# A change to a kernel

A Trainium2 kernel in raw Bass. Each change is traced through the code before it is run; then its result is given, and at the end why.

## The inputs

From the reference program:

~~~python
D_MODEL = 1024
BATCH = 1
SEQ = 512
DEPTH = 1
MIX_WIDTH = D_MODEL
ATTN_WIDTH = MIX_WIDTH // 2
POOL_WIDTH = MIX_WIDTH - ATTN_WIDTH
N_DIFF_HEADS = 4
DIFF_HEAD_DIM = ATTN_WIDTH // (2 * N_DIFF_HEADS)
DIFF_VALUE_DIM = 2 * DIFF_HEAD_DIM
ROT_DIM = DIFF_HEAD_DIM // 4
ROPE_THETA = 500000.0
Q_BLOCK = 128
POOL_WINDOWS = (2, 4, 8, 16)
N_POOL_GROUPS = len(POOL_WINDOWS)
POOL_GROUP_DIM = POOL_WIDTH // N_POOL_GROUPS
IN_COLS = 3 * ATTN_WIDTH + POOL_WIDTH
N_EXPERT_GROUPS = 4
EXPERTS_PER_GROUP = 8
N_EXPERTS = N_EXPERT_GROUPS * EXPERTS_PER_GROUP
TOP_K_IN_GROUP = 2
D_EXPERT = D_MODEL // 2
MOE_BLOCK = 128
RMS_EPS = 1e-6
N_MOD = 6
DEPTH_2 = 2
F32 = jnp.float32
GDN_HEADS = 6
GDN_DK = 64
GDN_DV = 64
GDN_CONV = 5
GDN_CHUNK = 64
GDN_QK_W = GDN_HEADS * GDN_DK
GDN_W = GDN_HEADS * GDN_DV
GDN_QKV_W = 2 * GDN_QK_W + GDN_W
MLA_HEADS = 6
MLA_NOPE = 64
MLA_ROPE = 32
MLA_V = 64
MLA_Q_RANK = 192
MLA_KV_RANK = 128
MLA_QBLOCK = 128
ROPE_THETA_2 = 10000.0
RWKV_HEADS = 4
def setup_inputs(seed=0):
    out = dict(first_inputs(seed))
    for name, value in second_inputs(seed + 1).items():
        if name != "x":
            out[name + "_2"] = value
    return out
def setup_inputs(seed=0):
    import zlib
    import numpy as np
    out = dict(_drawn_inputs(seed))
    spreads = {}
    factors = {'norm1_g': 8.0,
     'lambda_q1': 64.0,
     'lambda_k1': 7.563,
     'lambda_q2': 5.569,
     'lambda_k2': 8.0,
     'subln_g': 8.0,
     'pool_scale': 3.464,
     'norm2_g': 7.787,
     'b_router_group': 8.0,
     'b_router_expert': 8.0,
     'gdn_norm_g_2': 6.115,
     'mla_q_norm_g_2': 8.0,
     'mla_kv_norm_g_2': 8.0,
     'rwkv_w2_2': 3.186,
     'rwkv_a0_2': 3.741,
     'rwkv_k_k_2': 6.19,
     'rwkv_k_a_2': 5.74,
     'rwkv_ln_g_2': 6.559,
     'rwkv_ln_b_2': 7.101,
     'final_norm_g_2': 8.146}
    for name, (base, spread) in spreads.items():
        noise = np.random.default_rng([zlib.crc32(name.encode()), seed]).standard_normal(out[name].shape)
        drawn = base * np.exp(spread * noise) if base else spread * noise
        out[name] = jnp.asarray(drawn.astype(out[name].dtype))
    for name, factor in factors.items():
        out[name] = (out[name] * factor).astype(out[name].dtype)
    return out
~~~

## The kernel

This version passes the check below. Parts that the changes do not touch are left out, as marked.

~~~python
from contextlib import ExitStack
import numpy as np
import concourse.bass as bass
from concourse import mybir
F32 = mybir.dt.float32
I32 = mybir.dt.int32
U32 = mybir.dt.uint32
ALU = mybir.AluOpType
ACT = mybir.ActivationFunctionType
AX = mybir.AxisListType
P = 128
T = 512
D = 1024
KD = D // P
TT = T // P
UNIT = 4096
SLOTS = 6
EPS = 1e-6
HEADS, HD = 4, 64
N_EXP, FE = 32, 512
CAP = 64
HALF = D // 2
# ... lines 23 to 26 left out
POOL_W = (2, 4, 8, 16)
POOL_PAD = 8
P1 = {}
def _cols(table, spec):
    at = 0
# ... lines 32 to 45 left out
QK_M = NOPE + ROPE
# ... lines 47 to 60 left out
def take(eng, sem, value=1):
    eng.wait_ge(sem, value)
    eng.sem_clear(sem)
class Count:
    def __init__(self, eng, sem):
        self.eng, self.sem, self.n = eng, sem, 0
    def wait(self, more=1):
        self.n += more
        self.eng.wait_ge(self.sem, self.n)
    def clear(self):
        self.eng.sem_clear(self.sem)
        self.n = 0
class Chain:
    def __init__(self, eng, sem):
        self.eng, self.sem, self.n = eng, sem, 0
# ... lines 76 to 82 left out
    def wait(self):
        self.eng.wait_ge(self.sem, self.n)
# ... lines 85 to 89 left out
def build(nc, xT_d, par1, row1, cn, invcnt, w_ada, w_in, w_pool, w_out, w_rg, w_re, w_gate, w_up, w_down,
          w2, out):
    ctx = ExitStack()
    with ctx:
# ... lines 94 to 96 left out
        def sem(name):
            if name not in sems:
                sems[name] = ctx.enter_context(nc.semaphore(name))
            return sems[name]
# ... lines 101 to 122 left out
        hT = sb("hT", [P, KD, T])
# ... lines 124 to 131 left out
        work = arena[:, SLOTS * UNIT:SLOTS * UNIT + 13000]
        banks = ctx.enter_context(nc.psum_tensor("bank", [P, 8, 512], F32))
        bank = [banks[:, i, :] for i in range(8)]
        for_act = [sem(f"for_act{i}") for i in range(8)]
        for_dve = [sem(f"for_dve{i}") for i in range(8)]
        bank_free = [sem(f"bank_free{i}") for i in range(8)]
        slot_full = [sem(f"slot_full{i}") for i in range(SLOTS)]
        slot_free = [sem(f"slot_free{i}") for i in range(SLOTS)]
# ... lines 140 to 142 left out
        def par(name, i=0, n=1):
            a = P1[name][0] + i
            return p1[:, a:a + n]
# ... lines 146 to 148 left out
        class Area:
            def __init__(self, at=0, base=work, end=13000):
                self.at, self.base, self.end = at, base, end
            def __call__(self, *shape):
                n = int(np.prod(shape))
                ap = self.base[:, self.at:self.at + n]
                self.at += n
                assert self.at <= self.end, self.at
# ... lines 157 to 159 left out
                    ap = ap.rearrange("p (a b c) -> p a b c", a=shape[0], b=shape[1])
                if len(shape) == 4:
                    ap = ap.rearrange("p (a b c d) -> p a b c d", a=shape[0], b=shape[1], c=shape[2])
                return ap
# ... lines 164 to 169 stand in the diff
        rtmp = ar(2, T)
        ar.at = att0
        probs = ar(2, 2, T)
        wgt = ar(2, T)
# ... lines 174 to 184 stand in the diff
        w_router = sb("w_router", [P, KD, 36])
        stat = small[:, 32:48].rearrange("p (a b) -> p a b", a=2)
        subln = small[:, 24:25]
        rw = Area(att0)
# ... lines 189 to 195 left out
        am.at = 0
        X = [am(HALF) for _ in range(2)]
        XT = [am(4, 2, CAP) for _ in range(2)]
# ... lines 199 to 202 left out
        assert am.at <= 11000
        am.at = 11000
# ... lines 205 to 215 left out
        before = am(TT, N_EXP)
# ... lines 217 to 219 left out
        def ada_unit(n):
            return w_ada[0, :, n * 512:(n + 1) * 512].rearrange("(k p) n -> p k n", p=P)
        def in_unit(n):
            return w_in[0, :, n * 512:(n + 1) * 512].rearrange("(k p) n -> p k n", p=P)
        def out_unit(n):
            return w_out[0, :, n * 512:(n + 1) * 512].rearrange("(k p) n -> p k n", p=P)
        units = [ada_unit(n) for n in range(4)]
        ada_at, in_at = list(range(4)), []
# ... lines 228 to 234 stand in the diff
        assert N1 % SLOTS == 0
        def slot(n, k=8):
            return ring[:, n % SLOTS, :].rearrange("p (k n) -> p k n", k=k)
        w_in2, w_out2 = w2["w_in"], w2["w_out"]
# ... lines 239 to 241 left out
        a2.at += N_C2 % 2
        cosM, sinM = a2(T), a2(T)
        p2, row2 = a2(N_P2), a2(24)
        a2.at += a2.at % 2
        W0 = a2.at
# ... lines 247 to 336 left out
        def sp_second(sp):
            take(sp, sem("go_sp"))
            with sp.Fori(0, LAYERS) as l:
                def unit(n):
                    take(sp, slot_free[n % 2])
                    src, c, w = (w_in2, *UNITS2[n]) if n < 8 else (w_out2, 512 * (n - 8), 512)
                    src = src[bass.ds(l, 1), :, c:c + w].rearrange("a (k p) n -> p (a k) n", p=P)
                    sp.dma_start(slot2(n), src).then_inc(slot_full[n % 2], 16)
                unit(0)
                take(sp, sem("par_free"))
                sp.dma_start(p2, w2["par"][bass.ds(l, 1)].rearrange("a p n -> p (a n)")).then_inc(sem("par_full"), 16)
# ... lines 348 to 365 left out
            for k in range(KD):
                sp.wait_ge(sem("tiles_full"), k + 1)
                sp.dma_start(out_tiles[:, k, :], hT[:, k, :]).then_inc(sem("out_stored"), 16)
            sp.sem_clear(sem("tiles_full"))
            sp.wait_ge(sem("out_stored"), 16 * KD)
        def pe_second(pe, sumsq, add_lengths):
            def column(b, n, c, w, rows=None, tiles=False):
                lo = 0 if rows is None else rows
# ... lines 374 to 387 left out
            def norm_over_heads(i=0):
# ... lines 389 to 391 left out
                pe.matmul(bank[6 + j][:, :], blk, sq[:, j, :], start=True, stop=True).then_inc(for_act[6 + j], 1)
# ... lines 393 to 407 left out
            def gdn_chunks():
                t_full, y_full, v_full, uw_free = [[Count(pe, sem(f"{n}{d}")) for d in range(2)] for n in
                                                   ("g_t_full", "g_y_full", "g_v_full", "g_uw_free")]
                rk_full = [Count(pe, sem(f"g_rk_full{d}")) for d in range(2)]
                kk_free = Count(pe, sem("g_kk_free"))
                v_ch = Count(pe, sem("v_ch_full"))
                def values(i, b):
                    v_ch.wait()
                    to_tokens(b, g_v[i])
# ... lines 417 to 505 left out
            def gdn_recurrence():
                state, u_full = [[Count(pe, sem(f"{n}{d}")) for d in range(2)] for n in ("g_s_full", "g_u_full")]
# ... lines 508 to 853 left out
            def move(b, dst, src, func=ACT.Copy, **kw):
                take(act, for_act[b])
                chain(act.activation(dst, src, func, **kw))
                act.sem_inc(bank_free[b], 1)
# ... lines 858 to 905 left out
            def values(j, b):
                to_tokens(b, g_vtok[:, :, j * P:(j + 1) * P])
# ... lines 908 to 1200 left out
        def dve_second(dve, chain):
# ... lines 1202 to 1223 left out
            with dve.Fori(0, LAYERS) as l:
# ... lines 1225 to 1232 left out
                def shift(i, later):
                    to, at = (slice(0, T - 1), slice(1, T)) if later else (slice(1, T), slice(0, T - 1))
# ... lines 1235 to 1240 left out
                for i in range(9):
                    if i == 6:
                        take(dve, for_dve[2])
                        ab = bank[2][:, 0:96].rearrange("p (t c) -> p t c", t=TT)
                        bias = row2[:, 12:24].rearrange("p (o c) -> p o c", o=1).to_broadcast([P, TT, 12])
# ... lines 1246 to 1326 left out
                for n in range(NC_G):
                    if n > 0:
                        for d in range(2):
# ... lines 1330 to 1333 left out
                            dve.tensor_tensor(u, u, ws, ALU.subtract).then_inc(sem(f"g_u_full{d}"), 1)
# ... lines 1335 to 1356 left out
                z_done, x_full = Count(dve, sem("g_z_done")), Count(dve, sem("g_x_full"))
# ... lines 1358 to 1374 left out
                sw_full, func_full, km_full, k_done, bn_full, tok_full = [
                    Count(dve, sem(n)) for n in ("r_sw_full", "r_func_full", "r_km_full", "r_k_done", "r_bn_full", "r_tok_full")]
                t_done = [Count(dve, sem(f"g_t_done{d}")) for d in range(2)]
# ... lines 1378 to 1380 left out
                def decay_sums(ct, d):
                    SG, L, X = r_kr[:, ct, d, 0], r_kr[:, ct, d, 1], r_X[d]
# ... lines 1383 to 1392 left out
                def decayed(ct, d):
                    kt, rt, X = r_kr[:, ct, d, 0], r_kr[:, ct, d, 1], r_X[d]
# ... lines 1395 to 1449 left out
                ws_done, inc_done = [[Count(dve, sem(f"{n}{d}")) for d in range(2)] for n in ("g_ws_done", "g_inc_done")]
# ... lines 1451 to 1472 left out
                z_done, x_full = Count(dve, sem("g_z_done")), Count(dve, sem("g_x_full"))
# ... lines 1474 to 1540 left out
                for i in range(n + 1):
                    if i < n:
                        st = m_st[:, i % 4]
# ... lines 1544 to 1553 left out
                    if i >= 1:
                        j = (i - 1) % 4
                        st = m_st[:, j]
# ... lines 1557 to 1562 left out
                for m_ in range(8):
# ... lines 1564 to 1568 left out
                    if m_ % 4 == 3:
                        dve.sem_inc(slot_free[(8 + m_ // 4) % 2], 1)
# ... lines 1571 to 1582 left out
        def _(sp):
            sp.dma_start(xT[:], xT_d.rearrange("(k p) t -> p k t", p=P)).then_inc(sem("x_loaded"), 16)
            for n, u in enumerate(units):
                take(sp, slot_free[n % SLOTS])
                sp.dma_start(slot(n), u).then_inc(slot_full[n % SLOTS], 16)
            def expert_weights(e_j, e, ring_at):
                for i, (w, k) in enumerate(((w_gate, 8), (w_up, 8), (w_down, 4))):
                    take(sp, slot_free[ring_at + i])
                    src = w[0].rearrange("(i j) d n -> i j d n", j=1 if e_j is None else 2)
                    src = src[bass.ds(e, 1), 0 if e_j is None else e_j]
                    c = 1 if i < 2 else 2
                    src = src.rearrange("a (c p k) n -> p (a c) (k n)", c=c, p=P)
                    sp.dma_start(slot(ring_at + i, c), src).then_inc(slot_full[ring_at + i], 16)
# ... lines 1596 to 1605 left out
            for t in range(TT):
                sp.dma_start(y_tok[:, t], y_d[2 * t * P:2 * (t + 1) * P, :].rearrange("(p k) d -> p k d", k=2))\
                  .then_inc(slot_full[2 + t], 16)
# ... lines 1609 to 1611 left out
        def _(pool):
            for b in range(8):
                pool.sem_inc(bank_free[b], 1)
            for s in range(SLOTS):
                pool.sem_inc(slot_free[s], 1)
            for name in ("rs_free",):
                pool.sem_inc(sem(name), 1)
            for j in range(2):
                pool.sem_inc(sem(f"sg_free{j}"), 1)
# ... lines 1621 to 1639 stand in the diff
                pchain(pool.memset(X[j], 0.0))
            pool.wait_ge(sem("routed"), 1)
            for k in range(2):
                for t in range(TT):
# ... lines 1644 to 1655 left out
            def gather(j, block):
                take(pool, sem(f"x_free{j}"))
                pchain(pool.tensor_copy(cur[j], info_of(block)))
                pool.indirect_dma_start(
                    X[j], None, h_half, bass.IndirectOffsetOnAxis(ap=cur[j][:, 0:1].bitcast(U32), axis=0),
# ... lines 1661 to 1706 left out
        def _(pe):
            def add_lengths(total):
# ... lines 1709 to 1712 left out
                pe.matmul(bank[1][:, :], ones, sq[:, (KD - 1) % 2, :], start=False, stop=True).then_inc(for_act[1], 1)
            def sumsq(b, tiles, n0, mat=ones, rows=None):
                take(pe, bank_free[b])
                for i in range(tiles):
                    take(pe, sem(f"sq_full{(n0 + i) % 2}"))
                    r = P if rows is None else rows[i]
                    m = pe.matmul(bank[b][:, :], mat[0:r, :], sq[0:r, (n0 + i) % 2, :], start=(i == 0), stop=(i == tiles - 1))
                    if i < tiles - 1:
                        m.then_inc(sem(f"sq_free{(n0 + i) % 2}"), 1)
                m.then_inc(for_act[b], 1)
            pe.wait_ge(sem("params_loaded"), 16 * 3)
            pe.wait_ge(sem("silu_c"), 1)
            def mod_products(u):
# ... lines 1726 to 1728 left out
                for k in range(KD):
                    q = 32 * (k % 4)
                    mm = pe.matmul(bank[b][q:q + 32, :], small[:, k:k + 1].to_broadcast([P, 32]), slot(ada_at[u])[:, k, :],
                                   start=(k < 4), stop=(k >= 4))
                mm.then_inc(for_act[b], 1)
            def mod_columns(u):
# ... lines 1735 to 1737 left out
                for m in range(4):
                    col = 4 * (u % 4) + m
                    mm = pe.matmul(bank[7][:, col:col + 1], mod_rows[:, u % 2, m * P:(m + 1) * P], quarters, start=True, stop=True)
                if u % 4 == 3:
                    mm.then_inc(for_dve[7], 1)
            def mod_pair(n):
                for u in (4 + 2 * n, 5 + 2 * n):
                    mod_products(u)
                    if u > 4:
                        mod_columns(u - 1)
# ... lines 1748 to 1753 left out
            for n in range(2):
                s = in_at[n] % SLOTS
                take(pe, slot_full[s], 16)
                for m in range(4):
# ... lines 1758 to 1760 left out
                    for k in range(KD):
                        if n == 0 and m == 0:
                            pe.wait_ge(sem("h_ready"), k + 1)
                        mm = pe.matmul(bank[b][:, :], slot(s)[:, k, m * P:(m + 1) * P], hT[:, k, :],
                                       start=(k == 0), stop=(k == KD - 1))
                    mm.then_inc(for_act[b], 1)
                    if i > 0:
# ... lines 1768 to 1770 left out
                        pe.matmul(bank[4 + j % 2][:, :], const("rotA"), raw[:, j % 2, :], start=True,
                                  stop=True).then_inc(for_dve[4 + j % 2], 1)
                pe.wait_ge(sem("raw_ready"), n * 4 + 4)
                pe.sem_inc(slot_free[s], 1)
                mod_pair(n)
            take(pe, bank_free[5])
# ... lines 1777 to 1794 stand in the diff
                for k in range(KD):
                    mm = pe.matmul(bank[b][:, :], slot(s)[:, k, m * P:(m + 1) * P], hT[:, k, :],
# ... lines 1797 to 1802 stand in the diff
            steps = [(h, q) for h in range(HEADS) for q in range(TT)]
            def scores(i):
                h, q = steps[i]
                for c in range(2):
                    b = 2 * (i % 2) + c
                    take(pe, bank_free[b])
                    lo = c * HD
                    pe.matmul(bank[b][:, :], qkT[lo:lo + HD, h, q * P:(q + 1) * P], qkT[lo:lo + HD, 4 + h, :],
                              start=True, stop=True).then_inc(for_dve[b], 1)
            def weights(i):
                h, q = steps[i]
                take(pe, sem(f"wgt_full{i % 2}"))
                b = 4 + i % 2
                take(pe, bank_free[b])
                for kt in range(TT):
                    mm = pe.transpose(bank[b][:, kt * P:(kt + 1) * P], wgt[:, i % 2, kt * P:(kt + 1) * P], ident)
                mm.then_inc(for_act[b], 1)
            def values(i):
                h, q = steps[i]
                take(pe, sem(f"wT_full{i % 2}"))
                b = 6 + h % 2
                if q == 0:
                    take(pe, bank_free[b])
                for kt in range(TT):
                    mm = pe.matmul(bank[b][:, q * P:(q + 1) * P], v_tok[:, kt, h * P:(h + 1) * P],
                                   wTq[:, i % 2, kt * P:(kt + 1) * P], start=(kt == 0), stop=(kt == TT - 1))
                if q == TT - 1:
                    mm.then_inc(for_act[b], 1)
# ... lines 1831 to 1863 stand in the diff
            for k in range(KD):
                pe.wait_ge(sem("h_ready"), KD + k + 1)
                mm = pe.matmul(bank[0][0:36, :], w_router[:, k, :], hT[:, k, :], start=(k == 0), stop=(k == KD - 1))
            mm.then_inc(for_act[0], 1)
            def turn_h(t):
                for c in range(2):
                    b = 1 + c
                    take(pe, bank_free[b])
                    for k in range(4):
                        mm = pe.transpose(bank[b][:, k * P:(k + 1) * P], hT[:, 4 * c + k, t * P:(t + 1) * P], ident)
                    mm.then_inc(for_act[b], 1)
            turn_h(0)
            take(pe, bank_free[0])
            for t in range(TT):
                mm = pe.transpose(bank[0][:, t * 36:(t + 1) * 36], lgT[:, t * P:(t + 1) * P], ident[0:36, 0:36])
            mm.then_inc(for_dve[0], 1)
# ... lines 1880 to 1886 left out
            def turn_inputs(j):
                take(pe, sem(f"x_full{j}"))
                take(pe, bank_free[0])
                for k in range(4):
                    mm = pe.transpose(bank[0][:, k * P:(k + 1) * P], X[j][:, k:HALF:4], ident)
                mm.then_inc(for_dve[0], 1)
            def gate_up(j, ring_at):
                take(pe, sem(f"xt_full{j}"))
                for i, reader in ((0, for_act), (1, for_dve)):
# ... lines 1896 to 1898 left out
                    for k in range(KD):
                        for c in range(2):
                            mm = pe.matmul(bank[b][c * CAP:(c + 1) * CAP, 0:FE // 2], XT[j][:, k % 4, k // 4, :],
                                           slot(ring_at + i)[:, k, c * (FE // 2):(c + 1) * (FE // 2)], start=(k == 0),
                                           stop=(k == KD - 1))
                    mm.then_inc(reader[b], 1)
            def turn_hidden(j):
                take(pe, sem(f"hid_full{j}"))
                take(pe, bank_free[1])
                for f in range(2):
                    mm = pe.transpose(bank[1][:, f * P:(f + 1) * P], hid[:, j, f:FE // 2:2], ident)
                mm.then_inc(for_dve[1], 1)
            def down(j, ring_at):
# ... lines 1912 to 1914 left out
                for f in range(4):
                    for c in range(2):
                        mm = pe.matmul(bank[6 + j][c * CAP:(c + 1) * CAP, :], hidT[:, j, f % 2, f // 2, :],
                                       slot(ring_at + 2, 4)[:, f, c * HALF:(c + 1) * HALF], start=(f == 0), stop=(f == 3))
                mm.then_inc(for_act[6 + j], 1)
# ... lines 1920 to 1941 left out
            for d in range(KD + 1):
                b = d % 4
                if d < KD:
                    take(pe, bank_free[b])
                    for t in range(TT):
                        if d == 0:
                            pe.wait_ge(sem("y_summed"), t + 1)
                        mm = pe.transpose(bank[b][:, t * P:(t + 1) * P], y_tok[:, t, 0, d * P:(d + 1) * P], ident)
                    mm.then_inc(for_dve[b], 1)
# ... lines 1951 to 1959 left out
        def _(act):
# ... lines 1961 to 1964 left out
            act.dma_start(pool_w[:], w_pool[0].rearrange("g c d -> c g d")).then_inc(sem("pool_w_loaded"), 16)
# ... lines 1966 to 1968 left out
            act.activation(small[:, 0:8], par("c", 0, 8), ACT.Silu).then_inc(sem("silu_c"), 1)
            take(act, sem("args_full"))
            act.activation(small[:, 18:20], small[:, 16:18], ACT.Exp).then_inc(sem("func_full"), 1)
            def squares(src, tiles, n0=0):
                for i in range(tiles):
                    j = (n0 + i) % 2
                    take(act, sem(f"sq_free{j}"))
                    act.activation(sq[:, j, :], src(i), ACT.Square).then_inc(sem(f"sq_full{j}"), 1)
            def inverse_root(b, scale, last=1):
                take(act, for_act[b])
                chain(act.activation(rs[:], bank[b][:, :], ACT.Ln, bias=eps_col, scale=scale))
                act.sem_inc(bank_free[b], 1)
                act.sem_inc(sem(f"sq_free{last}"), 1)
                act.activation(rs[:], rs[:], ACT.Exp, scale=-0.5).then_inc(sem("rs_ready"), 1)
            def mod_moved(u):
                b = 6 * (u % 2)
                take(act, for_act[b])
                chain(act.activation(mod_rows[:, u % 2, :], bank[b][:, :], ACT.Copy))
                act.sem_inc(bank_free[b], 1)
                act.sem_inc(slot_free[ada_at[u] % SLOTS], 1)
                act.sem_inc(sem(f"wT_full{u % 2}"), 1)
# ... lines 1990 to 1992 left out
            for u in range(4):
                mod_moved(u)
            act.wait_ge(sem("mod_ready"), 1)
            for k in range(KD):
                act.wait_ge(sem("scaled"), k + 1)
                act.activation(hT[:, k, :], hT[:, k, :], ACT.Identity, bias=mod[:, k:k + 1]).then_inc(sem("h_ready"), 1)
            for i in range(8):
                b = 2 + i % 2
# ... lines 2001 to 2020 stand in the diff
                take(act, for_act[b])
# ... lines 2022 to 2040 stand in the diff
                take(act, for_act[b])
                act.sem_inc(sem(f"wgt_free{i % 2}"), 1)
                take(act, sem(f"wT_free{i % 2}"))
                chain(act.activation(wTq[:, i % 2, :], bank[b][:, :], ACT.Copy))
                act.sem_inc(bank_free[b], 1)
                act.sem_inc(sem(f"wT_full{i % 2}"), 1)
            def head_out(h):
                b = 6 + h % 2
                take(act, for_act[b])
# ... lines 2050 to 2064 stand in the diff
                    take(act, sem(f"sq_free{h % 2}"))
                    act.activation(sq[:, h % 2, :], mixT[:, h, :], ACT.Square).then_inc(sem(f"sq_full{h % 2}"), 1)
                if h > 0:
                    j = (h - 1) % 2
                    take(act, for_act[j])
                    chain(act.activation(rs_head(h - 1), bank[j][:, :], ACT.Ln, bias=eps_col, scale=1.0 / P))
                    act.sem_inc(bank_free[j], 1)
# ... lines 2072 to 2082 stand in the diff
                act.wait_ge(sem("x_mixed"), i + 1)
                take(act, sem(f"sq_free{i % 2}"))
                act.activation(sq[:, i % 2, :], xT[:, i, :], ACT.Square).then_inc(sem(f"sq_full{i % 2}"), 1)
            inverse_root(1, 1.0 / D)
            for k in range(KD):
                act.wait_ge(sem("scaled"), KD + k + 1)
                act.activation(hT[:, k, :], hT[:, k, :], ACT.Identity, bias=mod[:, 24 + k:25 + k]).then_inc(sem("h_ready"), 1)
            take(act, for_act[0])
            chain(act.activation(lgT, bank[0][0:36, :], ACT.Copy))
            act.sem_inc(bank_free[0], 1)
            for t in range(TT):
                if t == 2:
                    take(act, sem("args_full"))
                    act.activation(rt_exp, rt_arg, ACT.Exp).then_inc(sem("func_full"), 1)
                for c in range(2):
# ... lines 2098 to 2100 left out
                    chain(act.activation(halves, bank[b].rearrange("p (q c k) -> p q c k", c=2, k=4), ACT.Copy))
# ... lines 2102 to 2104 left out
            for k in range(2):
                chain(act.activation(hT[0:QK_M, 2 + k, :], hT[0:QK_M, 2 + k, :], ACT.Sin))
            act.wait_ge(sem("h_stored"), 16 * TT)
            def gated(j, ring_at):
# ... lines 2109 to 2112 left out
                act.sem_inc(slot_free[ring_at], 1)
                act.sem_inc(sem(f"sg_full{j}"), 1)
            def downed(j, ring_at):
# ... lines 2116 to 2119 left out
                act.sem_inc(slot_free[ring_at + 2], 1)
# ... lines 2121 to 2142 left out
            for k in range(KD):
                act.wait_ge(sem("x_moe"), k + 1)
                for j, kw in ((0, {}), (1, {"scale": par("final_g", k)})):
                    take(act, sem(f"sq_free{j}"))
                    act.activation(sq[:, j, :], xT[:, k, :], ACT.Square, **kw).then_inc(sem(f"sq_full{j}"), 1)
# ... lines 2148 to 2151 left out
            for r in (rs[:], rs_final):
                act.activation(r, r, ACT.Exp, scale=-0.5).then_inc(sem("rs_full"), 1)
            act_second(act, chain)
        @block.vector
        def _(dve):
# ... lines 2157 to 2161 left out
            dve.tensor_reduce(small[:, 16:18], lam_p, AX.X, ALU.add).then_inc(sem("args_full"), 1)
# ... lines 2163 to 2165 left out
            chain(dve.tensor_scalar(subln, par("subln_g"), 0.8, None, ALU.mult))
            def modulation(first, b):
                take(dve, for_dve[b])
                c0 = first
                chain(dve.tensor_tensor(mod[:, c0:c0 + 16], bank[b][:, 0:16], par("b_ada", c0, 16), ALU.add))
# ... lines 2171 to 2176 left out
            def normed(which, n):
                dve.wait_ge(sem("rs_ready"), n)
                for k in range(KD):
                    dve.scalar_tensor_tensor(hT[:, k, :], xT[:, k, :], gs[:, which, k:k + 1], rs[:],
                                             ALU.mult, ALU.mult).then_inc(sem("scaled"), 1)
            modulation(0, 7)
            gains(0, par("norm1_g", 0, 8))
            normed(0, 1)
            for i in range(8):
                b = 4 + i % 2
                dve.wait_ge(sem("raw_ready"), i + 1)
                chain(dve.tensor_tensor(qkT[:, i, :], raw[:, i % 2, :], const("cosA"), ALU.mult))
                take(dve, for_dve[b])
# ... lines 2190 to 2243 stand in the diff
                                               ALU.mult, ALU.add))
                dve.sem_inc(bank_free[4 + m % 4], 1)
                dve.sem_inc(sem("x_mixed"), 1)
                if m % 4 == 3:
                    dve.sem_inc(slot_free[(out_at + m // 4) % SLOTS], 1)
            normed(1, 6)
            take(dve, for_dve[0])
            bias = r1[:, 256:292].rearrange("p (a b) -> p a b", a=1).to_broadcast([P, TT, 36])
            chain(dve.tensor_tensor(lg, bank[0][:, 0:TT * 36].rearrange("p (a b) -> p a b", a=TT), bias, ALU.add))
            dve.sem_inc(bank_free[0], 1)
            iota = const("iota").rearrange("p (a b) -> p a b", a=1)
            def first_max(vals, n, hot, mx):
                chain(dve.tensor_reduce(mx, vals, AX.X, ALU.max))
# ... lines 2257 to 2259 left out
                chain(dve.tensor_reduce(rt_i, rt_t[:, :, 0:n], AX.X, ALU.min))
# ... lines 2261 to 2266 left out
            chain(dve.tensor_reduce(e_in, rt_big.rearrange("p t g e -> p t e g"), AX.X, ALU.add))
# ... lines 2268 to 2271 left out
            dve.tensor_tensor(rt_arg.rearrange("p (t n) -> p t n", t=TT)[:, :, 4:5], m_2, m_1, ALU.subtract).then_inc(sem("args_full"), 1)
# ... lines 2273 to 2350 left out
            def hidden(j, block, ring_at):
# ... lines 2352 to 2357 left out
                dve.sem_inc(slot_free[ring_at + 1], 1)
# ... lines 2359 to 2485 left out
def second_inputs(a, put):
# ... lines 2487 to 2491 left out
    par, row = [], []
# ... lines 2493 to 2530 left out
~~~

## The check

Each version is built for the chip and then run in the instruction-level simulator with its race detector on. The run must end, and the outputs must be finite and agree with the reference within bounds. A version can fail by a data race, a semaphore race, a deadlock, NaN or inf, wrong values, a read of memory that it has not written, or a refusal by the build. The simulator fills memory that was never written with NaN and refuses most reads of bytes that still belong to an earlier tile.

## Change 1, to the kernel above

~~~diff
--- before.py
+++ after.py
@@ -164,6 +164,7 @@
         ar = Area()
         qkT = ar(8, T)
         v_tok = ar(TT, 512)
+        u_at = ar.at
         u_pad = ar(4, T + 2 * POOL_PAD)
         att0 = ar.at
         raw = ar(2, T)
@@ -174,11 +175,12 @@
         wTq = ar(2, T)
         x_sum = probs[:, 0, 0, :]
         mod_rows = wTq
-        inv_c = work[:, 0:4 * T].rearrange("p (a b) -> p a b", a=4)
-        pool_a = work[:, 4 * T:4 * T + 2 * (T + 16)].rearrange("p (a b) -> p a b", a=2)
+        inv_c = probs.rearrange("p a c n -> p (a c) n")
         sq = sb("sq", [P, 2, T])
         rs = sb("rs", [P, T])
         gs = sb("gs", [P, 2, 8])
+        pool_a = [wgt.rearrange("p a b -> p (a b)")[:, 0:T + 16], sq[:].rearrange("p a b -> p (a b)")[:, 0:T + 16]]
+        probs3 = [probs[:, 0], probs[:, 1], work[:, u_at:u_at + 2 * T].rearrange("p (c n) -> p c n", c=2)]
         mixT = hT
         lgT = sq[0:36, 0, :]
         pool_w = sb("pool_w", [P, 4, P])
@@ -228,7 +230,7 @@
         for n in range(4):
             in_at.append(len(units))
             ada_at += [len(units) + 1, len(units) + 2]
-            units += [in_unit(n), ada_unit(4 + 2 * n), ada_unit(5 + 2 * n)]
+            units += [in_unit((0, 1, 3, 2)[n]), ada_unit(4 + 2 * n), ada_unit(5 + 2 * n)]
         units += [out_unit(n) for n in range(2)]
         out_at = len(units) - 2
         N1 = len(units)
@@ -1621,19 +1623,25 @@
                 pool.sem_inc(sem(f"x_free{j}"), 1)
                 pool.sem_inc(sem(f"yb_free{j}"), 1)
                 pool.sem_inc(sem(f"sq_free{j}"), 1)
-                pool.sem_inc(sem(f"probs_free{j}"), 1)
                 pool.sem_inc(sem(f"wgt_free{j}"), 1)
                 pool.sem_inc(sem(f"wT_free{j}"), 1)
             pool.memset(u_pad, 0.0).then_inc(sem("pad_zero"), 1)
-            pool.wait_ge(sem("scores_done"), 1)
+            pool.wait_ge(sem("qk_ready"), 8)
             for g in range(4):
                 pool.dma_start(inv_c[:, g, :], invcnt[g:g + 1, :].to_broadcast([P, T])).then_inc(sem("inv_loaded"), 16)
             pchain = Chain(pool, sem("pool_chain"))
-            pool.wait_ge(sem("pooled"), 1)
+            share = Count(pool, sem("probs_free1"))
+            for i in range(HEADS * TT):
+                second = probs3[i % 3][:, 1, :]
+                share.wait()
+                pchain(pool.tensor_scalar(second, second, stat[:, i % 2, 7:8], None, ALU.mult))
+                pool.sem_inc(sem("probs_full1"), 1)
+            share.clear()
+            pool.wait_ge(sem("mix_ready"), 1)
             pchain(pool.memset(info, NO_SLOT))
             pool.dma_start(slot_d.rearrange("r c -> (r c)").rearrange("(s n) -> s n", s=P), info.rearrange("p b c -> p (b c)")).then_inc(sem("slot_table"), 16)
             pool.wait_ge(sem("slot_table"), 16)
-            pool.wait_ge(sem("mix_ready"), 8)
+            pool.wait_ge(sem("mix_ready"), 4)
             add_squares(pool, pchain, x_sum)
             pool.wait_ge(sem("h_stored"), 16 * TT)
             for j in range(2):
@@ -1777,18 +1785,6 @@
             pe.matmul(bank[5][:, :], const("rotA"), raw[:, 1, :], start=True, stop=True).then_inc(for_dve[5], 1)
             s = in_at[2] % SLOTS
             take(pe, slot_full[s], 16)
-            for t in range(TT):
-                b = 2 + t % 2
-                take(pe, bank_free[b])
-                for k in range(KD):
-                    mm = pe.matmul(bank[b][:, :], hT[:, k, t * P:(t + 1) * P], slot(s)[:, k, :],
-                                   start=(k == 0), stop=(k == KD - 1))
-                mm.then_inc(for_act[b], 1)
-            pe.wait_ge(sem("v_ready"), TT)
-            pe.sem_inc(slot_free[s], 1)
-            mod_pair(2)
-            s = in_at[3] % SLOTS
-            take(pe, slot_full[s], 16)
             for m in range(4):
                 b = 2 + m % 2
                 take(pe, bank_free[b])
@@ -1797,6 +1793,25 @@
                                    start=(k == 0), stop=(k == KD - 1))
                 mm.then_inc(for_act[b], 1)
             pe.wait_ge(sem("u_ready"), 4)
+            pe.sem_inc(slot_free[s], 1)
+            mod_pair(2)
+            s = in_at[3] % SLOTS
+            take(pe, slot_full[s], 16)
+            for t in range(TT):
+                b = 2 + t % 2
+                take(pe, bank_free[b])
+                for k in range(KD):
+                    mm = pe.matmul(bank[b][:, :], hT[:, k, t * P:(t + 1) * P], slot(s)[:, k, :],
+                                   start=(k == 0), stop=(k == KD - 1))
+                mm.then_inc(for_act[b], 1)
+            pe.wait_ge(sem("pool_w_loaded"), 16)
+            for g in range(4):
+                b = 2 + g % 2
+                take(pe, bank_free[b])
+                pe.wait_ge(sem("pooled"), g + 1)
+                pe.matmul(bank[b][:, :], pool_w[:, g, :], u_pad[:, g, 0:T], start=True,
+                          stop=True).then_inc(for_act[b], 1)
+            pe.wait_ge(sem("v_ready"), TT)
             pe.sem_inc(slot_free[s], 1)
             mod_pair(3)
             mod_columns(11)
@@ -1831,33 +1846,35 @@
                 else:
                     mm.then_inc(sem(f"wT_free{i % 2}"), 1)
             pe.wait_ge(sem("qk_ready"), 8)
-            for i in range(len(steps) + 3):
+            for i in range(len(steps) + 5):
                 if i < len(steps):
                     scores(i)
-                if 2 <= i < len(steps) + 2:
-                    weights(i - 2)
-                if i >= 3:
-                    values(i - 3)
-            for h in range(HEADS):
-                sumsq(h % 2, 1, h)
-            pe.wait_ge(sem("pool_w_loaded"), 16)
-            for g in range(4):
-                b = 2 + g % 2
-                take(pe, bank_free[b])
-                pe.wait_ge(sem("pooled"), g + 1)
-                pe.matmul(bank[b][:, :], pool_w[:, g, :], u_pad[:, g, 0:T], start=True,
-                          stop=True).then_inc(for_act[b], 1)
-            pe.wait_ge(sem("mix_ready"), 8)
-            for i in range(KD):
-                s = (out_at + i // 4) % SLOTS
-                if i % 4 == 0:
-                    take(pe, slot_full[s], 16)
-                b = 4 + i % 4
-                take(pe, bank_free[b])
-                for k in range(KD):
-                    mm = pe.matmul(bank[b][:, :], slot(s)[:, k, (i % 4) * P:(i % 4 + 1) * P], mixT[:, k, :],
-                                   start=(k == 0), stop=(k == KD - 1))
-                mm.then_inc(for_dve[b], 1)
+                if i >= 5:
+                    values(i - 5)
+                if 3 <= i < len(steps) + 3:
+                    weights(i - 3)
+            def projected(i, lo, hi):
+                for n in range(lo, hi):
+                    k = (n + 4) % KD
+                    if i == 0 and n >= 4:
+                        pe.wait_ge(sem("mix_ready"), k + 1)
+                    mm = pe.matmul(bank[4 + i % 4][:, :], slot(out_at + i // 4)[:, k, (i % 4) * P:(i % 4 + 1) * P], mixT[:, k, :],
+                                   start=(n == 0), stop=(n == KD - 1))
+                return mm
+            pe.wait_ge(sem("u_ready"), 8)
+            take(pe, slot_full[out_at % SLOTS], 16)
+            for i in range(4):
+                take(pe, bank_free[4 + i])
+                projected(i, 0, 4)
+                if i < 2:
+                    for h in (2 * i, 2 * i + 1):
+                        sumsq(h % 2, 1, h)
+            for i in range(4):
+                projected(i, 4, KD).then_inc(for_dve[4 + i], 1)
+            take(pe, slot_full[(out_at + 1) % SLOTS], 16)
+            for i in range(4, KD):
+                take(pe, bank_free[i])
+                projected(i, 0, KD).then_inc(for_dve[i], 1)
             add_lengths(x_sum)
             pe.wait_ge(sem("router_loaded"), 32)
             take(pe, bank_free[0])
@@ -2001,20 +2018,12 @@
                 take(act, for_act[b])
                 if i >= 2:
                     act.wait_ge(sem("qk_ready"), i - 1)
-                chain(act.activation(raw[:, i % 2, :], bank[b][:, :], ACT.Copy))
+                chain(act.activation(raw[:, i % 2, :], bank[b][:, :], ACT.Copy, scale=HD ** -0.5 if i < HEADS else 1.0))
                 act.sem_inc(bank_free[b], 1)
                 act.sem_inc(sem("raw_ready"), 1)
                 if i % 4 == 3:
                     mod_moved(4 + i // 2 - 1)
                     mod_moved(5 + i // 2 - 1)
-            for t in range(TT):
-                b = 2 + t % 2
-                take(act, for_act[b])
-                chain(act.activation(v_tok[:, t, :], bank[b][:, :], ACT.Copy))
-                act.sem_inc(bank_free[b], 1)
-                act.sem_inc(sem("v_ready"), 1)
-            mod_moved(8)
-            mod_moved(9)
             act.wait_ge(sem("pad_zero"), 1)
             for m in range(4):
                 b = 2 + m % 2
@@ -2022,19 +2031,33 @@
                 chain(act.activation(u_pad[:, m, POOL_PAD:POOL_PAD + T], bank[b][:, :], ACT.Copy))
                 act.sem_inc(bank_free[b], 1)
                 act.sem_inc(sem("u_ready"), 1)
+            mod_moved(8)
+            mod_moved(9)
+            for t in range(TT):
+                b = 2 + t % 2
+                take(act, for_act[b])
+                chain(act.activation(v_tok[:, t, :], bank[b][:, :], ACT.Copy))
+                act.sem_inc(bank_free[b], 1)
+                act.sem_inc(sem("v_ready"), 1)
+            for g in range(4):
+                take(act, for_act[2 + g % 2])
+                chain(act.activation(mixT[:, 4 + g, :], bank[2 + g % 2][:, :], ACT.Copy, scale=par("pool_scale", g)))
+                act.sem_inc(bank_free[2 + g % 2], 1)
+                act.sem_inc(sem("u_ready"), 1)
             mod_moved(10)
             mod_moved(11)
             steps = [(h, q) for h in range(HEADS) for q in range(TT)]
+            mixed = Count(act, sem("probs_free0"))
             def exps(i):
-                take(act, sem(f"probs_free{i % 2}"))
+                if i >= 3:
+                    mixed.wait()
                 for c in range(2):
                     b = 2 * (i % 2) + c
                     take(act, sem(f"max_full{i % 2}{c}"))
-                    chain(act.activation(probs[:, i % 2, c, :], bank[b][:, :], ACT.Exp,
-                                         bias=stat[:, i % 2, c:c + 1], scale=HD ** -0.5,
+                    chain(act.activation(probs3[i % 3][:, c, :], bank[b][:, :], ACT.Exp, bias=stat[:, i % 2, c:c + 1],
                                          accum_out=stat[:, i % 2, 2 + c:3 + c]))
                     act.sem_inc(bank_free[b], 1)
-                act.sem_inc(sem(f"probs_full{i % 2}"), 1)
+                act.sem_inc(sem("probs_full0"), 1)
             def move(i):
                 h, q = steps[i]
                 b = 4 + i % 2
@@ -2050,15 +2073,15 @@
                 chain(act.activation(mixT[:, h, :], bank[b][:, :], ACT.Copy))
                 act.sem_inc(bank_free[b], 1)
                 act.sem_inc(sem("wT_free1"), 1)
-            for i in range(len(steps) + 4):
+            for i in range(len(steps) + 5):
                 if i < len(steps):
                     exps(i)
-                if i >= 4 and steps[i - 4][1] == TT - 1:
-                    head_out(steps[i - 4][0])
-                if 2 <= i < len(steps) + 2:
-                    move(i - 2)
-                if i == len(steps):
-                    act.sem_inc(sem("scores_done"), 1)
+                if i >= 5 and steps[i - 5][1] == TT - 1:
+                    head_out(steps[i - 5][0])
+                if 3 <= i < len(steps) + 3:
+                    move(i - 3)
+            mixed.wait(3)
+            mixed.clear()
             rs_head = lambda h: probs[:, h // 2, h % 2, :]
             for h in range(HEADS + 1):
                 if h < HEADS:
@@ -2072,11 +2095,6 @@
                     act.sem_inc(sem(f"sq_free{j}"), 1)
             for h in range(HEADS):
                 act.activation(rs_head(h), rs_head(h), ACT.Exp, scale=-0.5).then_inc(sem("rs_ready"), 1)
-            for g in range(4):
-                take(act, for_act[2 + g % 2])
-                chain(act.activation(mixT[:, 4 + g, :], bank[2 + g % 2][:, :], ACT.Copy, scale=par("pool_scale", g)))
-                act.sem_inc(bank_free[2 + g % 2], 1)
-                act.sem_inc(sem("mix_ready"), 1)
             act.dma_start(pool_w[:].rearrange("p a b -> p (a b)").bitcast(I32), w2["positions"].to_broadcast([P, T]))\
                .then_inc(sem("const2_full"), 16)
             for i in range(KD):
@@ -2190,54 +2208,60 @@
                 chain(dve.tensor_tensor(rtmp[:, i % 2, :], bank[b][:, :], const("sinA"), ALU.mult))
                 dve.sem_inc(bank_free[b], 1)
                 dve.tensor_tensor(qkT[:, i, :], qkT[:, i, :], rtmp[:, i % 2, :], ALU.add).then_inc(sem("qk_ready"), 1)
+            dve.wait_ge(sem("qk_ready"), 8)
+            dve.wait_ge(sem("inv_loaded"), 64)
+            for g, w in enumerate(POOL_W):
+                dve.wait_ge(sem("u_ready"), g + 1)
+                n = T + 2 * POOL_PAD
+                src, k, into = u_pad[:, g, :], 1, 0
+                while k < w:
+                    n -= k
+                    chain(dve.tensor_tensor(pool_a[into][:, 0:n], src[:, 0:n], src[:, k:k + n], ALU.add))
+                    src, k, into = pool_a[into], 2 * k, 1 - into
+                lo = POOL_PAD - w // 2
+                chain(dve.tensor_tensor(pool_a[into][:, 0:T], src[:, lo:lo + T], inv_c[:, g, :], ALU.mult))
+                chain(dve.tensor_tensor(pool_a[into][:, 0:T], pool_a[into][:, 0:T],
+                                        u_pad[:, g, POOL_PAD:POOL_PAD + T], ALU.subtract))
+                dve.tensor_copy(u_pad[:, g, 0:T], pool_a[into][:, 0:T]).then_inc(sem("pooled"), 1)
+                dve.wait_ge(sem("pooled"), g + 1)
             modulation(16, 7)
             modulation(32, 7)
             gains(1, par("norm2_g", 0, 8))
-            dve.wait_ge(sem("qk_ready"), 8)
             steps = [(h, q) for h in range(HEADS) for q in range(TT)]
             def maxima(i):
                 for c in range(2):
                     b = 2 * (i % 2) + c
                     take(dve, for_dve[b])
-                    st = stat[:, i % 2, :]
-                    chain(dve.tensor_reduce(st[:, 4 + c:5 + c], bank[b][:, :], AX.X, ALU.max))
-                    dve.tensor_scalar(st[:, c:c + 1], st[:, 4 + c:5 + c], -HD ** -0.5, None,
-                                      ALU.mult).then_inc(sem(f"max_full{i % 2}{c}"), 1)
-            def combine(i):
-                take(dve, sem(f"probs_full{i % 2}"))
+                    dve.tensor_reduce(stat[:, i % 2, c:c + 1], bank[b][:, :], AX.X, ALU.max,
+                                      negate=True).then_inc(sem(f"max_full{i % 2}{c}"), 1)
+            summed, scaled = Count(dve, sem("probs_full0")), Count(dve, sem("probs_full1"))
+            def shares(i):
                 st = stat[:, i % 2, :]
-                pr = probs[:, i % 2]
+                summed.wait()
                 chain(dve.reciprocal(st[:, 6:8], st[:, 2:4]))
                 chain(dve.tensor_tensor(st[:, 7:8], st[:, 7:8], small[:, 21:22], ALU.mult))
-                chain(dve.tensor_scalar(pr[:, 1, :], pr[:, 1, :], st[:, 7:8], None, ALU.mult))
+                dve.sem_inc(sem("probs_free1"), 1)
+            def combine(i):
+                pr = probs3[i % 3]
+                scaled.wait()
                 take(dve, sem(f"wgt_free{i % 2}"))
-                chain(dve.scalar_tensor_tensor(wgt[:, i % 2, :], pr[:, 0, :], st[:, 6:7], pr[:, 1, :],
+                chain(dve.scalar_tensor_tensor(wgt[:, i % 2, :], pr[:, 0, :], stat[:, i % 2, 6:7], pr[:, 1, :],
                                                ALU.mult, ALU.subtract))
                 dve.sem_inc(sem(f"wgt_full{i % 2}"), 1)
-                dve.sem_inc(sem(f"probs_free{i % 2}"), 1)
-            for i in range(len(steps) + 1):
+                dve.sem_inc(sem("probs_free0"), 1)
+            for i in range(len(steps) + 2):
                 if i < len(steps):
                     maxima(i)
-                if i >= 1:
-                    combine(i - 1)
+                if 1 <= i < len(steps) + 1:
+                    shares(i - 1)
+                if i >= 2:
+                    combine(i - 2)
+            summed.clear()
+            scaled.clear()
             for h in range(HEADS):
                 dve.wait_ge(sem("rs_ready"), 2 + h)
                 dve.scalar_tensor_tensor(mixT[:, h, :], mixT[:, h, :], subln, probs[:, h // 2, h % 2, :], ALU.mult,
                                          ALU.mult).then_inc(sem("mix_ready"), 1)
-            dve.wait_ge(sem("inv_loaded"), 64)
-            for g, w in enumerate(POOL_W):
-                n = T + 2 * POOL_PAD
-                src, k, into = u_pad[:, g, :], 1, 0
-                while k < w:
-                    n -= k
-                    chain(dve.tensor_tensor(pool_a[:, into, 0:n], src[:, 0:n], src[:, k:k + n], ALU.add))
-                    src, k, into = pool_a[:, into, :], 2 * k, 1 - into
-                lo = POOL_PAD - w // 2
-                chain(dve.tensor_tensor(pool_a[:, into, 0:T], src[:, lo:lo + T], inv_c[:, g, :], ALU.mult))
-                chain(dve.tensor_tensor(pool_a[:, into, 0:T], pool_a[:, into, 0:T],
-                                        u_pad[:, g, POOL_PAD:POOL_PAD + T], ALU.subtract))
-                dve.tensor_copy(u_pad[:, g, 0:T], pool_a[:, into, 0:T]).then_inc(sem("pooled"), 1)
-                dve.wait_ge(sem("pooled"), g + 1)
             for m in range(8):
                 take(dve, for_dve[4 + m % 4])
                 chain(dve.scalar_tensor_tensor(xT[:, m, :], bank[4 + m % 4][:, :], mod[:, 16 + m:17 + m], xT[:, m, :],
~~~

### Trace

1. The diff, hunk by hunk.
   - `u_at` names the start of `u_pad`.
   - `inv_c` moves to `probs`. `pool_a` becomes a pair of views, on `wgt` and `sq`. `probs3` is three buffers, the third on `u_pad`.
   - Input units are loaded in the order 0, 1, 3, 2.
   - Pool: the initial `probs_free` increments go, `inv_c` loads after `qk_ready` 8, a 16-trip scaling loop is added, and the `info` gate and `mix_ready` counts change.
   - PE: u comes before v, the pooled matmuls come before attention, the attention skew is longer, and the output projection is split.
   - ACT: q is scaled at evacuation, u, v and the pooled outputs are reordered, and `exps` uses three buffers.
   - DVE: pooling moves before `modulation(16,7)`, `negate=True` appears, and `combine` splits into `shares` and `combine`.

2. Layout in floats: `qkT` 0–4096, `v_tok` to 6144, `u_pad` 4·528 to 8256 (`att0`). `raw` is 8256–9280 and `rtmp` 9280–10304. `probs` covers exactly those two, `wgt` reaches 11328 and `wTq`/`mod_rows` 12352. `probs3[2]` is 6144–7168, inside `u_pad`. `pool_a` views are 528 wide; the largest write is n = 527. No bound is crossed.

3. Can the `inv_c` DMA hit live `raw` or `rtmp`? Pool waits `qk_ready` 8. The eighth increment is on the add that reads `rtmp`. Each add follows `take(dve, for_dve[b])`, set by the rotA matmul that reads `raw`, and the chained `cosA` product. All readers are done. DVE waits `inv_loaded` 64, four DMAs of 16, before reading.

4. Is `sq` idle when `pool_a[1]` uses it? Its last readers are the norm1 sum matmuls. `normed(0,1)` waits `rs_ready` 1, which ACT raises after taking the bank those matmuls filled. ACT writes `sq` next in the head loop, after it has taken the pooled results, which follow `pooled`. `wgt` has no earlier user in the printed layout, and `combine(0)` is on DVE itself after chained pooling.

5. Pooling trips. For w=2: k=1 writes `pool_a[0]` with n=527, lo=7 reads 7:519, and the product goes to `pool_a[1]`. For w=16: n = 527, 525, 521, 513, lo=0, product in `pool_a[0]`. The values match the old arithmetic. `u_ready` g+1 gates each group, and ACT's copy already waited for `pad_zero`.

6. Does the reordered u/v match weights and slots? `in_at` is 4, 7, 10, 13, and index 2 now holds unit 3 (u), index 3 unit 2 (v). Slot 10%6=4 is freed after `u_ready` 4, and unit 16 reuses it. Slot 1 is freed after `v_ready` 4. ACT drains u, mods 8 and 9, v, pooled, mods 10 and 11, which is PE's production order. Banks 2 and 3 alternate with one take per fill.

7. Could DVE's delayed `modulation(16,7)` hang PE? `mod_columns(7)` ends its group in `mod_pair(2)`. `mod_columns(8)` may wait there for bank 7; its opening lines are left out. DVE reaches the modulation once pooling ends, and pooling needs only `u_ready` 4 and the DMA, both before `mod_pair(2)`. ACT's `mod_moved(8)` and `mod_moved(9)` need products 8 and 9, issued before `mod_columns(8)`. No cycle follows.

8. `mixT` is `hT`. ACT writes `mixT[:, 4+g]` after taking all four v banks. The Trainium skill's TensorE page says matmuls complete in program order, so the last v take covers every read of `hT` by the input projections. Heads 0–3 are written later still.

9. Attention buffers. `exps(0..2)` do not wait. ACT has by then taken pooled g=3, whose matmul waited `pooled` 4, so `inv_c` and `u_pad` are dead. `exps(3)` waits `probs_free0` ≥ 1, meaning `combine(0)`. `exps(15)` waits 13, meaning `combine(12)`, the same buffer 0. The final `mixed.wait(3)` reaches 16, the clear follows, and `rs_head` then writes `probs`.

10. Is `stat`, still two rows, deep enough for the longer pipe? `exps(i+2)` overwrites columns 2:4 only after `maxima(i+2)`, in DVE trip i+2; `shares(i)` was chained in trip i+1. `shares(i+2)` overwrites 6:8 in trip i+3, after `combine(i)` in trip i+2, which waited for Pool's scaling. `maxima(i+2)` overwrites 0:2 after `scores(i+2)`, which took banks that `exps(i)` released. Two rows suffice.

11. Deadlock test at trip 8. PE `scores(8)` needs `exps(6)`, then `values(3)` needs `move(3)` from ACT trip 6, then `weights(5)` needs `combine(5)` from DVE trip 7, which needs `exps(6)` and Pool's fifth scaling. ACT `exps(8)` needs `combine(5)`. `head_out(0)` runs in ACT trip 8 with `values(3)`, then `move(5)` takes `wT_free1` that `head_out` just raised. Last trips: PE and ACT 20 do step 15, and DVE 17 does `combine(15)`. Counts of 16 close on `probs_full0`, `probs_full1` and `probs_free1` before each clear.

12. Scores. q rows i<4 are scaled by 0.125 before the linear rotation, so `scale` in Exp may go. `negate=True` must give minus the maximum to serve as bias. The Trainium skill does not say; the printed use fits a negated result. Pool's `tensor_scalar` has only SBUF operands, so the ban on PSUM for that engine is respected.

13. Projection. `n` 0–3 use k 4–7 after `u_ready` 8; `n` 4–7 use k 0–3 with `mix_ready` 1–4. Partial groups sit open in bank 4, then in banks 4 and 5, while `sumsq` uses banks 0 and 1. The Trainium skill's PSUM page limits `first_mm` clearing to its own bank, so no partial sum is lost. Banks 6 and 7 come from `head_out(2)` and `head_out(3)`, before ACT's head loop.

14. Pool's `info` memset now waits `mix_ready` 1. That follows all attention reads of `wgt` and `wTq`, though heads 1–3 of `probs` are still being read. The line placing `info` is left out. `x_sum` is `probs[:,0,0]`, read for head 0; `mix_ready` 4 covers it.

15. The riskiest new access is `probs3[2]` over `u_pad`; it closes with ACT's `take(act, for_act[2 + g % 2])` for g=3. Next is Pool's in-place scaling, closed by `scaled.wait()` in `combine`. No printed line yields a fault; the residue is `negate` and the unseen placement of `info`. The forecast is a pass.

Verdict before the run: it passes the check (chance of passing: 83 in 100).

### Result

The version passed the check. It also gave the right result on a Trainium2 chip.

## Why change 1 passed

A near version produced NaN or inf:

~~~text
NonfiniteError: dt.float32@bank_set:[[4096, 128], [1, 512]]_acted has 61669 nonfinite elements, 94.09942626953125%
~~~

From that version to this one:

~~~diff
--- before.py
+++ after.py
@@ -2233,5 +2233,5 @@
                     b = 2 * (i % 2) + c
                     take(dve, for_dve[b])
-                    dve.tensor_reduce(stat[:, i % 2, c:c + 1], bank[b][:, :], AX.X, ALU.min,
+                    dve.tensor_reduce(stat[:, i % 2, c:c + 1], bank[b][:, :], AX.X, ALU.max,
                                       negate=True).then_inc(sem(f"max_full{i % 2}{c}"), 1)
             summed, scaled = Count(dve, sem("probs_full0")), Count(dve, sem("probs_full1"))
~~~

The place most easily broken is the bias of the score exponentials. The change drops the separate multiply by `-HD ** -0.5` and lets one reduction make the bias: `dve.tensor_reduce(stat[:, i % 2, c:c + 1], bank[b][:, :], AX.X, ALU.max, negate=True)`. ACT then computes Exp of score plus that bias, with q already scaled by `scale=HD ** -0.5 if i < HEADS else 1.0`. With the row maximum negated, every exponent argument is at most about 0, so no exponential overflows, and the row sum in `accum_out` is at least about 1, so `dve.reciprocal` is finite.

The near version differs only in `ALU.min`. Its bias is minus the row minimum, so arguments run from 0 up to the row's whole spread. The message reports 61669 nonfinite elements in a `bank_set` tensor of 128 by 512 marked `_acted`, the shape of one score bank; it likely is the output of that Exp, though it names no instruction. 61669 of 65536 is 94.1 percent, so most scores lie far above their row minimum. The rule, subtract the row maximum before Exp, comes from the code's arithmetic; the message reports only nonfinite elements, which the overflow explains. Buffer ordering holds separately: `exps(i)` waits for `combine(i - 3)`.

The trace in hindsight. The forecast was right. Step 12 decided it: it found that `negate=True` "must give minus the maximum to serve as bias" and left that open as a guess; the pass settles it for the simulator, and the chip result agrees. Step 12 did not say what a wrong bias would do, which is the near version's fault. Step 7 rested on the left-out opening of `mod_columns` and step 14 on the left-out line placing `info`; the pass shows no failure from either. Step 4's "no earlier user in the printed layout" also leaned on unseen lines. Step 11 miscounts in one place: `combine(5)` waits for a count of 6, which is Pool's sixth scaling and not its fifth; its deadlock argument stands all the same.

To carry over. When a softmax's maximum, sign and scale are folded into fewer instructions, check that the Exp bias is still minus the row maximum in the same scaled units as the scores, so that no argument rises above about zero.
